# A change to a kernel

A Trainium2 kernel in raw Bass. Each change is traced through the code before it is run; then its result is given, and at the end why.

## The inputs

From the reference program:

~~~python
D_MODEL = 1024
BATCH = 1
SEQ = 256
DEPTH = 2
HEAD_DIM = 64
GDN_WIDTH = 3 * D_MODEL // 8
CONV_WIDTH = D_MODEL // 4
FOX_WIDTH = D_MODEL - GDN_WIDTH - CONV_WIDTH
MIX_WIDTH = GDN_WIDTH + CONV_WIDTH + FOX_WIDTH
GDN_HEADS = GDN_WIDTH // HEAD_DIM
FOX_HEADS = FOX_WIDTH // HEAD_DIM
GDN_SHORT_CONV = 4
GDN_CHUNK = 64
CONV_KERNEL = 31
FOX_BLOCK = 128
FFN_DENSE = ((8 * D_MODEL // 3 + 127) // 128) * 128
N_EXPERTS = 8
TOP_K = 2
FFN_EXPERT = 7 * D_MODEL // 2
MOE_BLOCK = 128
N_DENSE = (DEPTH + 1) // 2
N_MOE = DEPTH // 2
DEEPNORM_ALPHA = (2 * DEPTH) ** 0.25
DEEPNORM_BETA = (8 * DEPTH) ** -0.25
LN_EPS = 1e-5
NORM_EPS = 1e-6
IN_SIZES = (GDN_WIDTH, GDN_WIDTH, GDN_WIDTH, GDN_HEADS, GDN_HEADS, GDN_WIDTH,
            2 * CONV_WIDTH,
            FOX_WIDTH, FOX_WIDTH, FOX_WIDTH, FOX_HEADS)
IN_COLS = sum(IN_SIZES)
DEPTH_2 = 1
CHUNK = 64
Q_BLOCK = 128
A_HEADS = 8
A_HEAD_DIM = 64
A_WIDTH = A_HEADS * A_HEAD_DIM
IDX_HEADS = 4
IDX_DIM = 64
TOPK_MAX = 256
def setup_inputs(seed=0):
    out = dict(first_inputs(seed))
    for name, value in second_inputs(seed + 1).items():
        if name != "x":
            out[name + "_2"] = value
    return out
def setup_inputs(seed=0):
    import zlib
    import numpy as np
    out = dict(_drawn_inputs(seed))
    spreads = {}
    factors = {'gdn_norm_w': 3.026,
     'cnv_dw_b': 3.656,
     'cnv_ln_g': 3.473,
     'cnv_ln_b': 7.7,
     'ffn1_norm_2': 4.639,
     'mix_norm_2': 3.427,
     'a_q_gain_2': 8.0,
     'a_k_gain_2': 8.0,
     'ssm_lambda_re_2': 64.0,
     'ssm_lambda_im_2': 27.8,
     'ssm_log_dt_2': 30.232,
     'ssm_b_re_2': 39.816,
     'ssm_b_im_2': 40.448,
     'ssm_c_re_2': 40.36,
     'ssm_c_im_2': 39.4,
     'mem_norm_2': 8.0,
     'm_q_gain_2': 8.0,
     'm_k_gain_2': 8.0,
     'ffn2_norm_2': 7.118,
     'final_norm_2': 7.762,
     'rel_bias_2': 4.414}
    for name, (base, spread) in spreads.items():
        noise = np.random.default_rng([zlib.crc32(name.encode()), seed]).standard_normal(out[name].shape)
        drawn = base * np.exp(spread * noise) if base else spread * noise
        out[name] = jnp.asarray(drawn.astype(out[name].dtype))
    for name, factor in factors.items():
        out[name] = (out[name] * factor).astype(out[name].dtype)
    return out
~~~

## The kernel

This version passes the check below. Parts that the changes do not touch are left out, as marked.

~~~python
from contextlib import ExitStack
import numpy as np
import concourse.bass as bass
from concourse import mybir
F32 = mybir.dt.float32
F32R = mybir.dt.float32r
I32 = mybir.dt.int32
ALU = mybir.AluOpType
ACT = mybir.ActivationFunctionType
AX_X = mybir.AxisListType.X
P = 128
D = 1024
T = 256
TT = T // P
DT = D // P
DEPTH = 2
ALPHA = float((2 * DEPTH) ** 0.25)
LN_EPS, NORM_EPS = 1e-5, 1e-6
HD = 64
GW, CW, XW = 384, 256, 384
H = GW // HD
HP = H // 2
# ... lines 23 to 29 left out
C_QKV, C_DECAY, C_GATE = 0, 1152, 1164
C_GLUA, C_GLUB, C_FQ, C_FV, IN_COLS = 1548, 1804, 2060, 2828, 3218
PROJ = [(C_DECAY, 198, "tokA"), (C_FV, 195, "tokC"), (C_FV + 195, 195, "tokC")]
# ... lines 33 to 41 left out
LEVELS = 6
NEG = -1.0e30
HEADS1 = DEPTH * H
AH, IH, MH = 8, 4, 4
# ... lines 46 to 98 left out
    at, out = 0, {}
# ... lines 100 to 113 left out
        self.eng, self.sem, self.n = eng, sem, 0
    def do(self, ins):
        self.n += 1
        ins.then_inc(self.sem, 1)
    def settle(self):
        self.eng.wait_ge(self.sem, self.n)
class Ring:
    def __init__(self, data, loaded, used, hi_done, lo_done, shift=0):
        self.data, self.loaded, self.used, self.shift = data, loaded, used, shift
        self.hi_done, self.lo_done = hi_done, lo_done
        self.before = None
# ... lines 125 to 162 left out
def two_block_kernel(nc, a, out):
    CO, CONST_W = constant_offsets()
    with ExitStack() as ctx:
# ... lines 166 to 179 left out
        def sem(name):
            if name not in S:
                S[name] = ctx.enter_context(nc.semaphore(name))
            return S[name]
        bank = [ctx.enter_context(nc.psum_tensor(f"bank{i}", [P, 512], F32)) for i in range(8)]
        def bk(i, *dims):
            n = int(np.prod(dims))
            v = bank[i][:, 0:n]
            if len(dims) == 2:
                v = v.rearrange("p (a b) -> p a b", a=dims[0])
            if len(dims) == 3:
                v = v.rearrange("p (a b c) -> p a b c", a=dims[0], b=dims[1])
            return v
        consts = sb("consts_sb", [P, CONST_W])
        def const(name, k=0, w=None):
            o, width = CO[name]
            w = w or width
            return consts[:, o + k * w:o + (k + 1) * w]
        ident, ones, half = const("ident"), const("ones"), const("half")
# ... lines 199 to 207 left out
        cln = sb("cln", [P, DEPTH, 2, CW])
# ... lines 209 to 213 left out
        arena = sb("arena", [P, ARENA])
        class Area:
            def __init__(self, at=0):
                self.at = at
            def __call__(self, *dims):
                n = int(np.prod(dims))
                v = arena[:, self.at:self.at + n]
                self.at += n
                if self.at > ARENA:
                    raise ValueError(self.at)
                names = "abcd"[:len(dims)]
                if len(dims) > 1:
                    v = v.rearrange("p (" + " ".join(names) + ") -> p " + " ".join(names),
                                    **{k: d for k, d in zip(names[:-1], dims[:-1])})
                return v
# ... lines 229 to 240 left out
        ar = Area()
        mixed = ar(TT, D)
        tokA, tokC = ar(TT, 396), ar(TT, 390)
        at_qkv_raw = ar.at
        qkv_raw = ar(9, 3 + T)
        qkv = ar(9, T)
        fqk = ar(6, T)
        uraw = ar(2, TAPS - 1 + T)
        sigb = ar(2, T)
        uconv = sigb
        at_gm = ar.at
        GM, GU = ar(TT, H, P), ar(TT, H, P)
        X, Y = GM, GU
# ... lines 254 to 265 stand in the diff
        sq = Zs
        rn = Cl[0].rearrange("p a b c -> p (a b c)").rearrange("p (a b) -> p a b", a=6)
        def ffn_buffers(which, at, silu):
            ar = Area(at)
            return (silu, ar(2, TT, FC), split_parts(f"hT_hi{which}", "arena", ar.at, 2, 2, T),
                    split_parts(f"hT_lo{which}", "arena", ar.at + 4 * T, 2, 2, T))
        ar = Area()
# ... lines 273 to 287 left out
        ss12, rr12 = sm(TT * H), sm(TT * H)
        bst, mv, std, rstd = sm(TT, 2, 6), sm(TT, 2), sm(TT), sm(TT)
        fneg, fsum, frec = sm(H, TT), sm(H, TT), sm(H, TT)
# ... lines 291 to 296 left out
        ar = Area()
# ... lines 298 to 304 left out
        bias = ar(AH, 3 * P)
# ... lines 306 to 320 left out
        over = Area(at_q)
# ... lines 322 to 345 left out
        def bc(ap, axis, n):
            v = ap.unsqueeze(axis)
            shape = list(v.shape)
            shape[axis] = n
            return v.broadcast_to(shape)
# ... lines 351 to 361 left out
        def pick(h):
            return slice(HD * (h % 2), HD * (h % 2) + HD)
        proj_on_act = [m for m in range(len(PROJ)) if m != GLUA_LOAD]
        def act_proj(l, m):
            return l * len(proj_on_act) + proj_on_act.index(m) + 1
# ... lines 367 to 458 left out
        def _(pool):
# ... lines 460 to 467 left out
            def mixer(l):
                pool.wait_ge(sem("logs_ready"), l + 1)
                for j in range(TT):
                    nc.gpsimd.tensor_tensor(four(GM[:, j]), bc(bc(const("gt64"), 1, HP), 1, 2), bc4(gs[:, j, 0:H], P), ALU.mult).then_inc(sem("masked_logs"), 1)
                    nc.gpsimd.tensor_tensor(four(GU[:, j]), bc(bc(const("le64"), 1, HP), 1, 2), bc4(gs[:, j, 0:H], P), ALU.mult).then_inc(sem("masked_logs"), 1)
                for j in range(TT):
                    nc.gpsimd.tensor_tensor(GF[:, j], bc(const("gt256", j, T), 1, H), bc(gs[:, j, H:2 * H], 2, T), ALU.mult).then_inc(sem("masked_forget"), 1)
                for j in range(TT):
                    pool.wait_ge(sem("gdn_act"), 12 * l + 1 + 2 * (j + 1))
                    nc.gpsimd.tensor_tensor(four(Dm[:, j]), four(Dm[:, j]), bc4(beta[:, j], P), ALU.mult).then_inc(sem("decay_beta"), 1)
                for j in range(TT):
                    pool.wait_ge(sem("gdn_act"), 12 * l + 5 + 2 * (j + 1))
                    nc.gpsimd.tensor_tensor(DTm[:, j], DTm[:, j], bc(const("le64"), 1, H), ALU.mult).then_inc(sem("decay_causal"), 1)
                for n in range(LEVELS):
                    for j in range(TT):
                        if n == 0:
                            pool.wait_ge(sem("lower_ready"), l * 4 + 2 * (j + 1))
                        if n >= 2:
                            pool.wait_ge(sem("inv_z"), l * 24 + (n - 2) * 4 + 4)
                        if n == 2:
                            pool.wait_ge(sem("inv_upd"), l * 24 + 4)
                        nc.gpsimd.tensor_tensor(Cl[n % 2][:, j], Lm[:, j], bc(const("lvl", n, P), 1, H), ALU.mult).then_inc(sem("coupling"), 1)
# ... lines 490 to 496 left out
            def states_parameters():
                g, tt = nc.gpsimd, nc.gpsimd.tensor_tensor
                pool.wait_ge(sem("params2_loaded"), 16 * 16)
                g.tensor_copy(relb_bc[0:32], bc(relb[0:32, :], 2, P)).then_inc(sem("pool_stage"), 1)
# ... lines 501 to 557 left out
            nc.gpsimd.tensor_copy(prow2[R2_LDT:R2_LDT + NS, :].rearrange("j (q p) -> j q p", q=2), bc(log_dt[0:NS, :], 2, HD)).then_inc(sem("dt_spread"), 1)
# ... lines 559 to 590 left out
            for j, (o, w) in enumerate(((0, P), (P, T))):
                first = 255 - P * j
                src = bass.AP(tensor=toep.tensor, offset=first, ap=[[511, P], [P * 512, AH], [1, w]])
                pool.dma_start(bias[:, :, o:o + w], src).then_inc(sem("bias_loaded"), 16)
            pool.wait_ge(sem("bias_loaded"), 32)
            pool.wait_ge(sem("dve_stage"), stage("keys_chosen"))
            for h in range(AH):
                nc.gpsimd.tensor_tensor(bias[:, h, :], bias[:, h, :], score, ALU.add).then_inc(sem("bias_ready"), 1)
# ... lines 599 to 601 left out
        def _(pe):
# ... lines 603 to 616 left out
            def mixer(l):
# ... lines 618 to 622 left out
                for m, (c, w, kind) in enumerate(PROJ):
                    ring.arrived(pe, n0 + m)
                    if m >= 4:
                        if m - 4 == GLUA_LOAD:
                            pe.wait_ge(sem("glu_ready"), l + 1)
                        else:
                            pe.wait_ge(sem("proj_act"), act_proj(l, m - 4))
# ... lines 630 to 653 left out
                for m in range(8):
                    j, hb, tr = m % 4 // 2, m % 2, m // 4
                    if m >= 3:
                        pe.wait_ge(sem("gdn_act"), 12 * l + m - 2)
                    src = (GU if tr else GM)[:, j, 3 * hb:3 * hb + 3, :].rearrange("p a b -> p (a b)")
                    mm(bk(4 + (m + 1) % 4, 384), const("gt64") if tr else const("le64"), src, start=True, stop=True).then_inc(sem("gdn_psum"), 1)
                for m in range(3):
# ... lines 661 to 666 stand in the diff
                for m, (t0, j) in enumerate([(3, 0), (3, 1), (6, 0), (6, 1)]):
# ... lines 668 to 674 stand in the diff
                        pe.wait_ge(sem("kv_scaled"), 6 * l + (2, 4, 5, 6)[m % 4])
                    for t in range(3):
                        h = 2 * t + hb
                        i = mm(bk(m % 4 + (0 if tr else 4), 3, P)[:, t], qkv[pick(h), 3 + h // 2, P * j:P * j + P],
                               qkv[pick(h), (0 if tr else 3) + h // 2, P * j:P * j + P], start=True, stop=True)
                    i.then_inc(sem("kk_psum"), 1)
                for n in range(LEVELS):
                    for g in range(4):
                        j, hb = g // 2, g % 2
# ... lines 684 to 691 left out
                        i.then_inc(sem("inv_z"), 1)
                    if n == 0:
                        continue
                    for g in range(4):
                        j, hb = g // 2, g % 2
                        pe.wait_ge(sem("inv_zs"), 4 * (5 * l + n - 1) + g + 1)
# ... lines 698 to 702 left out
                        for t in range(3):
                            h = 3 * hb + t
                            i = mm(bk(5 + 2 * (g % 2), 3, P)[:, t], X[:, j, h], Zs[:, j, h], start=True, stop=True)
                        i.then_inc(sem("inv_xy"), 1)
                pe.wait_ge(sem("inv_upd"), 4 * 6 * (l + 1))
                pe.wait_ge(sem("kv_scaled"), 6 * (l + 1))
                for j in range(TT):
                    for h in range(H):
                        i = mm(bk(j, H, HD)[:, h], Y[:, j, slot(h)], vb[:, j, HD * h:HD * h + HD], start=True, stop=True)
                    i.then_inc(sem("uw_psum"), 1)
                    for h in range(H):
# ... lines 714 to 719 stand in the diff
                    if n:
                        pe.wait_ge(sem("o_ready"), 4 * l + n)
                    for h in range(H):
                        i = mm(bk(4 + h % 2, HP, HD)[r, h // 2], wT[pick(h), j, h // 2, r], S_st[pick(h), h // 2, :], start=True, stop=True)
                    i.then_inc(sem("ws_psum"), 1)
                    for h in range(H):
                        mm(bk(2 + h % 2, HP, HD)[r, h // 2], qkv[pick(h), h // 2, P * j + CHUNK * (n % 2):P * j + CHUNK * (n % 2) + CHUNK], S_st[pick(h), h // 2, :], start=True, stop=True)
                    pe.wait_ge(sem("vnew_ready"), 2 * (4 * l + n + 1))
                    for h in range(H):
                        i = mm(bk(6, HP, HD)[pick(h), h // 2], kend[r, j, HD * h:HD * h + HD], u_sb[r, j, HD * h:HD * h + HD], start=True, stop=True)
                    i.then_inc(sem("supd_psum"), 1)
# ... lines 731 to 778 stand in the diff
                    n = n0 + len(PROJ) + m
                    ring.arrived(pe, n)
                    wt = ring.slot(n).rearrange("p (k c) -> p k c", k=DT)
                    for j in range(TT):
                        for k in range(DT):
# ... lines 784 to 837 left out
            def moe():
# ... lines 839 to 848 left out
                mm(bank[5][:, 2 * E:3 * E], ones, sel[:, 1], start=False, stop=True).then_inc(sem("pe_stage"), 1)
# ... lines 850 to 886 left out
            def prepare():
                pe.wait_ge(sem("params2_loaded"), 16 * 16)
                pe.wait_ge(sem("dt_spread"), 1)
                nc.tensor.transpose(bank[4][:, 0:ROWS2], prow2[0:ROWS2, :], ident[0:ROWS2, 0:ROWS2]).then_inc(sem("pcol_psum"), 1)
            def prepare_more():
# ... lines 892 to 902 left out
                for h in range(AH):
                    if h >= 2:
                        pe.wait_ge(sem("toep_act"), h - 1)
                    mm(bank[5 + h % 2][:, :], relb_bc[0:32, h, :], const("hot")[0:32, :], start=True, stop=True).then_inc(sem("toep_psum"), 1)
# ... lines 907 to 913 left out
            def branches():
# ... lines 915 to 949 left out
                for h in range(IH):
                    q = [qiT[pick(h), h // 2, P * j:P * j + P] for j in range(TT)]
                    mm(bank[4 + h][:, 0:P], q[0], kiT[pick(h), 0:P], start=True, stop=True)
                    mm(bank[4 + h][:, P:3 * P], q[1], kiT[pick(h), :], start=True, stop=True).then_inc(sem("idx_psum"), 1)
# ... lines 954 to 985 left out
                def scores(h):
                    b = 4 + h % 2
                    if h >= AH + 2:
                        pe.wait_ge(sem("head_p"), 2 * (HEADS1 + h - 1))
                    elif h >= 2:
                        pe.wait_ge(sem("head_biased"), HEADS1 + h - 1)
                    if h < AH:
                        mm(bank[b][:, 0:P], qaT[pick(h), h // 2, 0:P], kaT[pick(h), 0:P], start=True, stop=True)
                        i = mm(bank[b][:, P:3 * P], qaT[pick(h), h // 2, P:T], kaT[pick(h), :], start=True, stop=True)
                    else:
                        g = h - AH
                        for j in range(TT):
                            i = mm(bk(b, 2, T)[:, j], qmT[pick(g), g // 2, P * j:P * j + P], mkT[pick(g), g // 2, :], start=True, stop=True)
                    i.then_inc(sem("head_scores"), 1)
                def turn_p(h):
                    pe.wait_ge(sem("head_p"), 2 * (HEADS1 + h + 1))
                    if h >= 2:
                        pe.wait_ge(sem("head_pT"), HEADS1 + h - 1)
                    for t in range(3 if h < AH else 4):
                        i = nc.tensor.transpose(bk(6 + h % 2, 4, P)[:, t], ap_[h % 2][:, P * t:P * t + P], ident)
                    i.then_inc(sem("head_pT_psum"), 1)
                def weigh(h):
                    pe.wait_ge(sem("head_pT"), HEADS1 + h + 1)
                    pt = apT[h % 2]
                    if h < AH:
                        vv = [kva[:, j, HD:] for j in range(TT)]
                        mm(bk(2, AH, HD)[:, h], pt[:, 0:P], vv[0], start=True, stop=True)
                        mm(bk(3, AH, HD)[:, h], pt[:, P:2 * P], vv[0], start=True, stop=False)
                        i = mm(bk(3, AH, HD)[:, h], pt[:, 2 * P:3 * P], vv[1], start=False, stop=True)
                    else:
                        g = h - AH
                        if g == 0:
                            pe.wait_ge(sem("y_read"), 2)
                        for j in range(TT):
                            for k in range(TT):
                                i = mm(bk(j, MH, HD)[:, g], pt[:, P * (2 * j + k):P * (2 * j + k + 1)], mkv[:, k, T + HD * g:T + HD * g + HD], start=k == 0, stop=k == 1)
                    i.then_inc(sem("head_o"), 1)
# ... lines 1023 to 1031 left out
                pe.wait_ge(sem("head_pT"), HEADS1 + AH + MH)
# ... lines 1033 to 1091 left out
        def _(act):
            def a_(o, i, f, inc, **kw):
                nc.scalar.activation(o, i, f, **kw).then_inc(sem(inc), 1)
# ... lines 1095 to 1110 left out
            def high(f, at, r=0):
                f.ring.arrived(act, f.n0 + at, r)
                nc.scalar.activation(f.hi_slot(f.n0 + at), f.ring.slot(f.n0 + at), ACT.Copy).then_inc(f.ring.hi_done, 1)
# ... lines 1114 to 1148 left out
            def mixer(l):
# ... lines 1150 to 1191 left out
                for m in range(3):
                    act.wait_ge(sem("short_silu"), 9 * l + 2 * m + 2)
                    a_(sq.rearrange("p a b c -> p (a b c)")[:, 512 * m:512 * m + 512].rearrange("p (a b) -> p a b", a=2),
                       qkv[:, 2 * m:2 * m + 2, :], ACT.Square, "qk_squares")
                act.wait_ge(sem("gdn_psum"), 12 * l + 1)
                a_(eg[:, :, :], bk(4, TT, 24), ACT.Exp, "gdn_act")
                for m in range(8):
                    j, hb, tr = m % 4 // 2, m % 2, m // 4
                    act.wait_ge(sem("gdn_psum"), 12 * l + m + 2)
                    a_((DTm if tr else Dm)[:, j, 3 * hb:3 * hb + 3, :], bk(4 + (m + 1) % 4, 3, P), ACT.Exp, "gdn_act")
# ... lines 1202 to 1224 stand in the diff
                        act.wait_ge(sem("head_pT_psum"), H * l + h - 1)
                    a_(fp[h % 2][:, 0:P], fs[h % 2][:, 0:P], ACT.Exp, "head_p", bias=fneg[:, h, 0:1], accum_out=fsum[:, h, 0:1])
                    a_(fp[h % 2][:, P:3 * P], fs[h % 2][:, P:3 * P], ACT.Exp, "head_p", bias=fneg[:, h, 1:2], accum_out=fsum[:, h, 1:2])
                weights(0)
                for h in range(H):
                    if h + 1 < H:
                        weights(h + 1)
                    act.wait_ge(sem("head_pT_psum"), H * l + h + 1)
# ... lines 1233 to 1238 stand in the diff
                    high((ffn, experts)[l], at)
                norm_std(2 * l)
                (split_xT, xT_out)[l](3 * l + 2)
            def moe():
                f = experts
                act.wait_ge(sem("router_max"), 1)
                for j in range(TT):
                    a_(ex[:, j], lgt[:, j], ACT.Exp, "router_exp", bias=m1[:, j:j + 1])
# ... lines 1247 to 1298 left out
            def branches():
# ... lines 1300 to 1347 left out
                def weights(h):
                    act.wait_ge(sem("head_max"), HEADS1 + h + 1)
                    if h >= 2:
                        act.wait_ge(sem("head_pT_psum"), HEADS1 + h - 1)
# ... lines 1352 to 1360 left out
                for h in range(AH + MH):
                    if h + 1 < AH + MH:
                        weights(h + 1)
                    act.wait_ge(sem("head_pT_psum"), HEADS1 + h + 1)
                    if h >= 2:
                        act.wait_ge(sem("head_o"), HEADS1 + h - 1)
# ... lines 1367 to 1387 left out
            for l in range(DEPTH):
# ... lines 1389 to 1396 left out
                act.dma_start(cln[:, l, 0, :], a["cnv_ln_g"][l].partition_broadcast(P)).then_inc(ld, 16)
                act.dma_start(cln[:, l, 1, :], a["cnv_ln_b"][l].partition_broadcast(P)).then_inc(ld, 16)
# ... lines 1399 to 1424 left out
        def _(dve):
            v = nc.vector
            st = Steps(dve, sem("dve_steps"))
            def xT_out(u, scale=None, actT=actT, banks=(0, 1, 2, 3)):
                for b in (1, 3):
# ... lines 1430 to 1432 left out
                    else:
                        st.do(v.tensor_scalar(actT[:, 2 * b, :], bk(banks[b], 2, T)[:, 0], scale(2 * b), None, ALU.mult))
                        v.tensor_scalar(actT[:, 2 * b + 1, :], bk(banks[b], 2, T)[:, 1], scale(2 * b + 1), None, ALU.mult).then_inc(sem("xT_dve"), 1)
# ... lines 1436 to 1445 left out
            def low(f, at, r=0):
                dve.wait_ge(f.ring.hi_done, f.m0 + at + 1 + r * 6)
                w = f.ring.slot(f.n0 + at)
                v.tensor_tensor(f.lo_slot(f.n0 + at), w, f.hi_slot(f.n0 + at), ALU.subtract).then_inc(f.ring.lo_done, 1)
# ... lines 1450 to 1514 left out
            def mixer(l):
# ... lines 1516 to 1532 left out
                dve.wait_ge(sem("proj_act"), act_proj(l, 2))
# ... lines 1534 to 1541 left out
                v.tensor_tensor(gs[:, :, :], s1[:, :, :], bc(hpar[:, l, 12:24], 1, TT), ALU.mult).then_inc(sem("logs_ready"), 1)
                for t in range(9):
                    ld = 3 + t // 2
                    dve.wait_ge(sem("proj_act"), act_proj(l, ld))
# ... lines 1546 to 1554 left out
                dve.wait_ge(sem("proj_act"), act_proj(l, GLUA_LOAD - 1))
                v.tensor_tensor(uraw[:, :, TAPS - 1:], bk(GLUA_LOAD % 4, 2, T), sigb[:, :, :], ALU.mult).then_inc(sem("glu_ready"), 1)
                dve.wait_ge(sem("glu_ready"), l + 1)
                for k in range(TAPS):
                    if k:
                        st.settle()
                    for t in range(2):
                        if k == 0:
                            i = v.tensor_scalar(uconv[:, t, :], uraw[:, t, 0:T], taps(l, 0, t), pcol[:, l, R_DWB + t:R_DWB + t + 1], ALU.mult, ALU.add)
                        else:
                            i = v.scalar_tensor_tensor(uconv[:, t, :], uraw[:, t, k:k + T], taps(l, k, t), uconv[:, t, :], ALU.mult, ALU.add)
# ... lines 1566 to 1577 stand in the diff
                st.settle()
                for p in range(2):
                    for q in range(2):
                        st.do(v.tensor_copy(eglp[HD * q:HD * q + HD, :, p, :], eg[HD * q:HD * q + HD, :, 12 + 6 * p + q:18 + 6 * p:2]))
                for j in range(TT):
                    dve.wait_ge(sem("kv_tok"), 4 * l + j + 1)
                    kt = bk(j, H, HD)
                    v.tensor_tensor(kbe[:, j].rearrange("p (h d) -> p h d", h=H), kt, bc(cb[:, j], 2, HD), ALU.mult).then_inc(sem("kv_scaled"), 1)
                    v.tensor_tensor(kend[:, j].rearrange("p (h d) -> p h d", h=H), kt, bc(eg[:, j, 6:12], 2, HD), ALU.mult).then_inc(sem("kv_scaled"), 1)
                for j in range(TT):
                    dve.wait_ge(sem("kv_tok"), 4 * l + 2 + j + 1)
                    v.tensor_tensor(vb[:, j].rearrange("p (h d) -> p h d", h=H), bk(2 + j, H, HD), bc(beta[:, j], 2, HD), ALU.mult).then_inc(sem("kv_scaled"), 1)
                for m in range(4):
                    j, hb = m // 2, m % 2
                    dve.wait_ge(sem("kk_psum"), 8 * l + m + 1)
                    dve.wait_ge(sem("decay_beta"), 2 * l + j + 1)
                    v.tensor_tensor(Lm[:, j, 3 * hb:3 * hb + 3, :], bk(4 + m, 3, P), Dm[:, j, 3 * hb:3 * hb + 3, :], ALU.mult).then_inc(sem("lower_ready"), 1)
                for m in range(4):
                    j, hb = m // 2, m % 2
                    dve.wait_ge(sem("kk_psum"), 8 * l + 4 + m + 1)
                    dve.wait_ge(sem("decay_causal"), 2 * l + j + 1)
                    v.tensor_tensor(AT[:, j, 3 * hb:3 * hb + 3, :], bk(m, 3, P), DTm[:, j, 3 * hb:3 * hb + 3, :], ALU.mult).then_inc(sem("intra_ready"), 1)
                for n in range(LEVELS):
                    for g in range(4):
                        j, hb = g // 2, g % 2
                        hs = slice(3 * hb, 3 * hb + 3)
                        if n == 0:
                            dve.wait_ge(sem("inv_z"), 24 * l + g + 1)
                            st.do(v.tensor_tensor(X[:, j, hs, :], bc(ident, 1, 3), Cl[0][:, j, hs, :], ALU.subtract))
                            v.tensor_tensor(Y[:, j, hs, :], bc(ident, 1, 3), bk(g, 3, P), ALU.subtract).then_inc(sem("inv_upd"), 1)
# ... lines 1608 to 1611 left out
                        v.tensor_tensor(Y[:, j, hs, :], Y[:, j, hs, :], bk(5 + 2 * (g % 2), 3, P), ALU.subtract).then_inc(sem("inv_upd"), 1)
                v.tensor_copy(S_st[:, :, :], S_st[:, :, :]).then_inc(sem("state_ready"), 1)
                dve.wait_ge(sem("uw_act"), 4 * (l + 1))
                for n in range(4):
# ... lines 1616 to 1619 left out
                    for q in range(2):
                        uq = u_sb[r, j, :].rearrange("p (t q d) -> p q t d", q=2, d=HD)[:, q]
                        v.tensor_tensor(uq, uq, bk(4 + q, HP, HD)[r], ALU.subtract).then_inc(sem("vnew_ready"), 1)
                    dve.wait_ge(sem("supd_psum"), 4 * l + n + 1)
                    st.do(v.tensor_tensor(S_st[:, :, :], S_st[:, :, :], bc(eglp[:, j, p, :], 2, HD), ALU.mult))
                    for q in range(2):
# ... lines 1626 to 1631 stand in the diff
                dve.wait_ge(sem("gate_silu"), l + 1)
                for j in range(TT):
# ... lines 1634 to 1639 stand in the diff
                dve.wait_ge(sem("o_std"), l + 1)
                st.do(v.reciprocal(rr12[:, :], rr12[:, :]))
                st.settle()
                for j in range(TT):
                    m3 = mixed[:, j, 0:GW].rearrange("p (h d) -> p h d", h=H)
# ... lines 1645 to 1681 stand in the diff
                xT_out(3 * l + 1, lambda t: pcol[:, l, R_MIX + t:R_MIX + t + 1])
                for at in range(2):
                    low((ffn, experts)[l], at)
                for m in range(OUT_LOADS):
                    dve.wait_ge(ring.used, n0 + len(PROJ) + m + 1)
                    xs = x[:, :, FC * m:FC * m + FC]
# ... lines 1688 to 1694 left out
            def moe():
# ... lines 1696 to 1699 left out
                v.tensor_reduce(m1[:, :], lgt[:, :, :], AX_X, ALU.max, negate=True).then_inc(sem("router_max"), 1)
# ... lines 1701 to 1737 left out
                def choose(it):
# ... lines 1739 to 1741 left out
                    v.tensor_scalar(Pm[:, 1, :], const("iota"), poscol[:, 1:2], None, ALU.is_equal).then_inc(sem("perm_ready"), 1)
                def weigh(it):
                    v.tensor_copy(gcol[:, :], gate.rearrange("p j a e -> p j (a e)")[:, :, bass.ds(it, 1)].rearrange("p j o -> p (j o)")).then_inc(sem("gcol_ready"), 1)
                    dve.wait_ge(sem("gcol_ready"), it + 1)
                    v.tensor_scalar(PG[:, 0, :], Pm[:, 0, :], gcol[:, 0:1], None, ALU.mult)
                    v.tensor_scalar(PG[:, 1, :], Pm[:, 1, :], gcol[:, 1:2], None, ALU.mult).then_inc(sem("pg_ready"), 1)
# ... lines 1748 to 1824 left out
            def lambda_inverse():
# ... lines 1826 to 1829 left out
                v.reciprocal(q26[15][:, :], lam2[:, 0, :]).then_inc(sem("dve_stage"), 1)
# ... lines 1831 to 1836 left out
            def keys_norm():
# ... lines 1838 to 1841 left out
                v.tensor_reduce(ssq[:, 0:TT * MH].rearrange("p (j h) -> p j h", j=TT), mk_sq.rearrange("p j (h d) -> p j h d", d=HD), AX_X, ALU.add).then_inc(sem("dve_stage"), 1)
# ... lines 1843 to 1851 left out
            def branches():
# ... lines 1853 to 1858 left out
                v.tensor_reduce(ssq.rearrange("p (j h) -> p j h", j=TT), hbuf[:, :, 0:832].rearrange("p j (h d) -> p j h d", d=HD), AX_X, ALU.add).then_inc(sem("dve_stage"), 1)
# ... lines 1860 to 1922 left out
                for h in range(AH + MH):
                    dve.wait_ge(sem("head_scores"), HEADS1 + h + 1)
                    if h >= 2:
                        dve.wait_ge(sem("head_p"), 2 * (HEADS1 + h - 1))
                    if h < AH:
                        dve.wait_ge(sem("bias_ready"), h + 1)
                        v.tensor_tensor(al[h % 2], bk(4 + h % 2, 3 * P), bias[:, h, :], ALU.add).then_inc(sem("head_biased"), 1)
                        dve.wait_ge(sem("head_biased"), HEADS1 + h + 1)
                        st.do(v.tensor_reduce(aneg[:, h, 0:1], al[h % 2][:, 0:P], AX_X, ALU.max, negate=True))
                        v.tensor_reduce(aneg[:, h, 1:2], al[h % 2][:, P:3 * P], AX_X, ALU.max, negate=True).then_inc(sem("head_max"), 1)
                    else:
                        v.tensor_reduce(aneg[:, h, :], bk(4 + h % 2, TT, T), AX_X, ALU.max, negate=True).then_inc(sem("head_max"), 1)
                    if h == AH + 1:
                        op(v.reciprocal(arec[:, 0:AH], asum[:, 0:AH]))
                        dve.wait_ge(sem("head_o"), HEADS1 + AH)
# ... lines 1938 to 1942 left out
                dve.wait_ge(sem("head_p"), 2 * (HEADS1 + AH + MH))
                op(v.reciprocal(arec[:, AH:], asum[:, AH:]))
                dve.wait_ge(sem("head_o"), HEADS1 + AH + MH)
# ... lines 1946 to 2031 left out
~~~

## The check

Each version is built for the chip and then run in the instruction-level simulator with its race detector on. The run must end, and the outputs must be finite and agree with the reference within bounds. A version can fail by a data race, a semaphore race, a deadlock, NaN or inf, wrong values, a read of memory that it has not written, or a refusal by the build. The simulator fills memory that was never written with NaN and refuses most reads of bytes that still belong to an earlier tile. The race detector takes semaphore waits and drains, with what follows from them, as order. Queue order serves between TensorE's matmuls and transposes, except in the row-tile case below; on another engine it does not order a compute instruction's write after an earlier compute instruction's read, whatever the distance. It also counts as data races, when nothing orders them, two engines on one PSUM bank and 32-partition quadrant, reads included; two matmuls from different row tiles of one tiling mode into one bank and quadrant; and two Pool instructions in which different Q7 cores both read or both write the same 16 partitions, the cores being counted from each operand's start partition. A wait on an engine's compute instruction covers its earlier compute instructions. Most reads of SBUF or PSUM bytes last written under another tensor's name are refused, padding included.

## Change 1, to the kernel above

~~~diff
--- before.py
+++ after.py
@@ -254,12 +254,13 @@
         Dm, DTm = ar(TT, H, P), ar(TT, H, P)
         Lm, AT = Dm, DTm
         Cl = [ar(TT, H, P) for _ in range(2)]
+        at_cl = ar.at - TT * H * P
         Zs = ar(TT, H, P)
         kend, vb = ar(TT, GW), ar(TT, GW)
         GF = ar(TT, H, T)
         over = Area(at_qkv_raw)
         kbe, u_sb, wT = over(TT, GW), over(TT, GW), over(TT, HP, P)
-        over = Area(at_gm)
+        over = Area(at_cl)
         fs, fp, fpT = ([over(3 * P) for _ in range(2)] for _ in range(3))
         S_st = ar(HP, HD)
         oq = ar(GW)
@@ -661,6 +662,43 @@
                     pe.wait_ge(sem("gdn_act"), 12 * l + 6 + m)
                     pe.wait_ge(sem("qk_squares"), 3 * l + m + 1)
                     mm(bk(4 + (m + 9) % 4, 512), half, sq.rearrange("p a b c -> p (a b c)")[:, 512 * m:512 * m + 512], start=True, stop=True).then_inc(sem("gdn_psum"), 1)
+                pe.wait_ge(sem("masked_forget"), 2 * (l + 1))
+                pe.wait_ge(sem("gdn_act"), 12 * (l + 1))
+                pe.wait_ge(sem("proj_act"), act_proj(l, len(PROJ) - 1))
+                def scores(h):
+                    b = 4 + h % 2
+                    if h >= 2:
+                        pe.wait_ge(sem("head_biased"), H * l + h - 1)
+                    q = [fqk[pick(h), h // 2, P * j:P * j + P] for j in range(TT)]
+                    k = fqk[pick(h), 3 + h // 2, :]
+                    mm(bank[b][:, 0:P], q[0], k[:, 0:P], start=True, stop=False)
+                    mm(bank[b][:, 0:P], const("le"), GF[:, 0, h, 0:P], start=False, stop=True)
+                    mm(bank[b][:, P:3 * P], q[1], k, start=True, stop=False)
+                    mm(bank[b][:, P:3 * P], ones, GF[:, 0, h, :], start=False, stop=False)
+                    mm(bank[b][:, P:3 * P], const("le"), GF[:, 1, h, :], start=False, stop=True).then_inc(sem("head_scores"), 1)
+                def turn_p(h):
+                    pe.wait_ge(sem("head_p"), 2 * (H * l + h + 1))
+                    if h >= 2:
+                        pe.wait_ge(sem("head_pT"), H * l + h - 1)
+                    for t in range(3):
+                        i = nc.tensor.transpose(bk(6 + h % 2, 3, P)[:, t], fp[h % 2][:, P * t:P * t + P], ident)
+                    i.then_inc(sem("head_pT_psum"), 1)
+                def weigh(h):
+                    pe.wait_ge(sem("head_pT"), H * l + h + 1)
+                    v = [tokC[:, j, HD * h:HD * h + HD] for j in range(TT)]
+                    pt = fpT[h % 2]
+                    mm(bk(2, H, HD)[:, h], pt[:, 0:P], v[0], start=True, stop=True)
+                    mm(bk(3, H, HD)[:, h], pt[:, P:2 * P], v[0], start=True, stop=False)
+                    mm(bk(3, H, HD)[:, h], pt[:, 2 * P:3 * P], v[1], start=False, stop=True).then_inc(sem("head_o"), 1)
+                scores(0)
+                for h in range(H):
+                    if h + 1 < H:
+                        scores(h + 1)
+                    turn_p(h)
+                    if h:
+                        weigh(h - 1)
+                weigh(H - 1)
+                pe.wait_ge(sem("fox_done"), l + 1)
                 pe.wait_ge(sem("qk_normed"), l + 1)
                 pe.wait_ge(sem("glu_ready"), l + 1)
                 pe.wait_ge(sem("proj_act"), act_proj(l, len(PROJ) - 1))
@@ -668,7 +706,6 @@
                     for t in range(3):
                         i = nc.tensor.transpose(bk(m, 3, P)[:, t], qkv[:, t0 + t, P * j:P * j + P], ident)
                     i.then_inc(sem("kv_tok"), 1)
-                pe.wait_ge(sem("gdn_act"), 12 * (l + 1))
                 for m in range(8):
                     j, hb, tr = m % 4 // 2, m % 2, m // 4
                     if tr:
@@ -714,6 +751,11 @@
                         i = mm(bk(2 + j, HP, P)[pick(h), h // 2], kbe[:, j, HD * h:HD * h + HD], Y[:, j, slot(h)], start=True, stop=True)
                     i.then_inc(sem("uw_psum"), 1)
                 pe.wait_ge(sem("uw_act"), 4 * (l + 1))
+                pe.wait_ge(sem("conv_done"), l + 1)
+                for j in range(TT):
+                    for t in range(2):
+                        i = nc.tensor.transpose(bk(j, 2, P)[:, t], uconv[:, t, P * j:P * j + P], ident)
+                    i.then_inc(sem("conv_tok"), 1)
                 for n in range(4):
                     j, r = n // 2, slice(CHUNK * (n % 2), CHUNK * (n % 2) + CHUNK)
                     pe.wait_ge(sem("state_ready"), 5 * l + n + 1)
@@ -731,48 +773,7 @@
                     for h in range(H):
                         i = mm(bk(7, H, HD)[r, h], AT[r, j, slot(h), r], u_sb[r, j, HD * h:HD * h + HD], start=True, stop=True)
                     i.then_inc(sem("o_psum"), 1)
-                pe.wait_ge(sem("conv_done"), l + 1)
-                for j in range(TT):
-                    for t in range(2):
-                        i = nc.tensor.transpose(bk(j, 2, P)[:, t], uconv[:, t, P * j:P * j + P], ident)
-                    i.then_inc(sem("conv_tok"), 1)
-                pe.wait_ge(sem("masked_forget"), 2 * (l + 1))
-                pe.wait_ge(sem("o_ready"), 4 * (l + 1))
-                def scores(h):
-                    b = 4 + h % 2
-                    if h >= 2:
-                        pe.wait_ge(sem("head_biased"), H * l + h - 1)
-                    q = [fqk[pick(h), h // 2, P * j:P * j + P] for j in range(TT)]
-                    k = fqk[pick(h), 3 + h // 2, :]
-                    mm(bank[b][:, 0:P], q[0], k[:, 0:P], start=True, stop=False)
-                    mm(bank[b][:, 0:P], const("le"), GF[:, 0, h, 0:P], start=False, stop=True)
-                    mm(bank[b][:, P:3 * P], q[1], k, start=True, stop=False)
-                    mm(bank[b][:, P:3 * P], ones, GF[:, 0, h, :], start=False, stop=False)
-                    mm(bank[b][:, P:3 * P], const("le"), GF[:, 1, h, :], start=False, stop=True).then_inc(sem("head_scores"), 1)
-                def turn_p(h):
-                    pe.wait_ge(sem("head_p"), 2 * (H * l + h + 1))
-                    if h >= 2:
-                        pe.wait_ge(sem("head_pT"), H * l + h - 1)
-                    for t in range(3):
-                        i = nc.tensor.transpose(bk(6 + h % 2, 3, P)[:, t], fp[h % 2][:, P * t:P * t + P], ident)
-                    i.then_inc(sem("head_pT_psum"), 1)
-                def weigh(h):
-                    pe.wait_ge(sem("head_pT"), H * l + h + 1)
-                    if h == 0:
-                        pe.wait_ge(sem("conv_ln"), 2 * (l + 1))
-                    v = [tokC[:, j, HD * h:HD * h + HD] for j in range(TT)]
-                    pt = fpT[h % 2]
-                    mm(bk(2, H, HD)[:, h], pt[:, 0:P], v[0], start=True, stop=True)
-                    mm(bk(3, H, HD)[:, h], pt[:, P:2 * P], v[0], start=True, stop=False)
-                    mm(bk(3, H, HD)[:, h], pt[:, 2 * P:3 * P], v[1], start=False, stop=True).then_inc(sem("head_o"), 1)
-                scores(0)
-                for h in range(H):
-                    if h + 1 < H:
-                        scores(h + 1)
-                    turn_p(h)
-                    if h:
-                        weigh(h - 1)
-                weigh(H - 1)
+                pe.wait_ge(sem("conv_out"), l + 1)
                 transpose_x(3 * l + 1, mixed, (sem("mixed_ready"), l + 1))
                 actT_arrived(3 * l + 1)
                 for m in range(OUT_LOADS):
@@ -1202,23 +1203,6 @@
                 for m in range(3):
                     act.wait_ge(sem("gdn_psum"), 12 * l + m + 10)
                     a_(rn[:, 2 * m:2 * m + 2, :], bk(4 + (m + 9) % 4, 2, T), ACT.Sqrt, "gdn_act", bias=NORM_EPS)
-                a_(tokA[:, :, 12:396], tokA[:, :, 12:396], ACT.Silu, "gate_silu")
-                for n in range(1, LEVELS):
-                    for g in range(4):
-                        j, hb = g // 2, g % 2
-                        act.wait_ge(sem("inv_z"), 24 * l + 4 * n + g + 1)
-                        a_(Zs[:, j, 3 * hb:3 * hb + 3, :], bk(g, 3, P), ACT.Copy, "inv_zs")
-                for j in range(TT):
-                    act.wait_ge(sem("uw_psum"), 4 * l + 2 * j + 1)
-                    a_(u_sb[:, j, :], bk(j, GW), ACT.Copy, "uw_act")
-                    act.wait_ge(sem("uw_psum"), 4 * l + 2 * j + 2)
-                    a_(wT[:, j], bk(2 + j, HP, P), ACT.Copy, "uw_act")
-                act.wait_ge(sem("o_sumsq"), l + 1)
-                a_(rr12[:, :], ss12[:, :], ACT.Sqrt, "o_std", scale=1.0 / HD, bias=NORM_EPS)
-                act.wait_ge(sem("conv_var"), l + 1)
-                a_(std[:, 0:TT], mv[:, :, 1], ACT.Sqrt, "conv_std", bias=LN_EPS)
-                act.wait_ge(sem("conv_normed"), l + 1)
-                a_(mixed[:, :, GW:GW + CW], mixed[:, :, GW:GW + CW], ACT.Silu, "conv_out")
                 def weights(h):
                     act.wait_ge(sem("head_max"), H * l + h + 1)
                     if h >= 2:
@@ -1233,6 +1217,23 @@
                     if h >= 2:
                         act.wait_ge(sem("head_o"), H * l + h - 1)
                     a_(fpT[h % 2], bk(6 + h % 2, 384), ACT.Copy, "head_pT")
+                a_(tokA[:, :, 12:396], tokA[:, :, 12:396], ACT.Silu, "gate_silu")
+                for n in range(1, LEVELS):
+                    for g in range(4):
+                        j, hb = g // 2, g % 2
+                        act.wait_ge(sem("inv_z"), 24 * l + 4 * n + g + 1)
+                        a_(Zs[:, j, 3 * hb:3 * hb + 3, :], bk(g, 3, P), ACT.Copy, "inv_zs")
+                for j in range(TT):
+                    act.wait_ge(sem("uw_psum"), 4 * l + 2 * j + 1)
+                    a_(u_sb[:, j, :], bk(j, GW), ACT.Copy, "uw_act")
+                    act.wait_ge(sem("uw_psum"), 4 * l + 2 * j + 2)
+                    a_(wT[:, j], bk(2 + j, HP, P), ACT.Copy, "uw_act")
+                act.wait_ge(sem("conv_var"), l + 1)
+                a_(std[:, 0:TT], mv[:, :, 1], ACT.Sqrt, "conv_std", bias=LN_EPS)
+                act.wait_ge(sem("o_sumsq"), l + 1)
+                a_(rr12[:, :], ss12[:, :], ACT.Sqrt, "o_std", scale=1.0 / HD, bias=NORM_EPS)
+                act.wait_ge(sem("conv_normed"), l + 1)
+                a_(mixed[:, :, GW:GW + CW], mixed[:, :, GW:GW + CW], ACT.Silu, "conv_out")
                 xT_out(3 * l + 1, lambda t: pcol[:, l, R_MIX + t:R_MIX + t + 1])
                 act.wait_ge(sem("mixed_ready"), l + 1)
                 for at in range(2):
@@ -1566,12 +1567,31 @@
                         if (k, t) != (TAPS - 1, 1):
                             st.do(i)
                 i.then_inc(sem("conv_done"), 1)
-                for m in range(3):
-                    dve.wait_ge(sem("gdn_act"), 12 * l + 10 + m)
-                    st.do(v.reciprocal(rn[:, 2 * m:2 * m + 2, :], rn[:, 2 * m:2 * m + 2, :]))
-                st.settle()
-                st.do(v.scalar_tensor_tensor(qkv[:, 0:3, :], qkv[:, 0:3, :], HD ** -0.5, rn[:, 0:3, :], ALU.mult, ALU.mult))
-                v.tensor_tensor(qkv[:, 3:6, :], qkv[:, 3:6, :], rn[:, 3:6, :], ALU.mult).then_inc(sem("qk_normed"), 1)
+                for h in range(H):
+                    dve.wait_ge(sem("head_scores"), H * l + h + 1)
+                    if h >= 2:
+                        dve.wait_ge(sem("head_p"), 2 * (H * l + h - 1))
+                    v.tensor_tensor(fs[h % 2], bk(4 + h % 2, 384), const("foxmask"), ALU.add).then_inc(sem("head_biased"), 1)
+                    dve.wait_ge(sem("head_biased"), H * l + h + 1)
+                    st.do(v.tensor_reduce(fneg[:, h, 0:1], fs[h % 2][:, 0:P], AX_X, ALU.max, negate=True))
+                    v.tensor_reduce(fneg[:, h, 1:2], fs[h % 2][:, P:3 * P], AX_X, ALU.max, negate=True).then_inc(sem("head_max"), 1)
+                    if h < 3:
+                        dve.wait_ge(sem("gdn_act"), 12 * l + 10 + h)
+                        st.do(v.reciprocal(rn[:, 2 * h:2 * h + 2, :], rn[:, 2 * h:2 * h + 2, :]))
+                    elif h == 3:
+                        st.settle()
+                        st.do(v.scalar_tensor_tensor(qkv[:, 0:3, :], qkv[:, 0:3, :], HD ** -0.5, rn[:, 0:3, :], ALU.mult, ALU.mult))
+                    elif h == 4:
+                        v.tensor_tensor(qkv[:, 3:6, :], qkv[:, 3:6, :], rn[:, 3:6, :], ALU.mult).then_inc(sem("qk_normed"), 1)
+                dve.wait_ge(sem("head_p"), 2 * H * (l + 1))
+                st.do(v.reciprocal(frec[:, :, :], fsum[:, :, :]))
+                st.settle()
+                dve.wait_ge(sem("head_o"), H * (l + 1))
+                for j in range(TT):
+                    i = v.tensor_tensor(mixed[:, j, GW + CW:].rearrange("p (h d) -> p h d", h=H), bk(2 + j, H, HD), bc(frec[:, :, j], 2, HD), ALU.mult)
+                    if j == 0:
+                        st.do(i)
+                i.then_inc(sem("fox_done"), 1)
                 dve.wait_ge(sem("qk_normed"), l + 1)
                 dve.wait_ge(sem("act_gate"), 3 * l + 3)
                 st.do(v.tensor_tensor(cb[:, :, :], beta[:, :, :], eg[:, :, 0:6], ALU.mult))
@@ -1626,6 +1646,13 @@
                         st.do(v.tensor_tensor(oq[r].rearrange("p (t q d) -> p q t d", q=2, d=HD)[:, q], bk(2 + q, HP, HD)[r], bc(eg[r, j, q:6:2], 2, HD), ALU.mult))
                     st.settle()
                     v.tensor_tensor(S_st[:, :, :], S_st[:, :, :], bk(6, HP, HD), ALU.add).then_inc(sem("state_ready"), 1)
+                    if n == 1:
+                        dve.wait_ge(sem("conv_tok"), 2 * (l + 1))
+                        for jt in range(TT):
+                            st.do(v.bn_stats(bst[:, jt, 0, :], bk(jt, CW)))
+                        st.settle()
+                        st.do(v.bn_aggr(mv[:, 0, :], bst[:, 0, 0, :]))
+                        v.bn_aggr(mv[:, 1, :], bst[:, 1, 0, :]).then_inc(sem("conv_var"), 1)
                     dve.wait_ge(sem("o_psum"), 4 * l + n + 1)
                     v.tensor_tensor(mixed[r, j, 0:GW], oq[r], bk(7, GW)[r], ALU.add).then_inc(sem("o_ready"), 1)
                 dve.wait_ge(sem("o_ready"), 4 * (l + 1))
@@ -1634,6 +1661,15 @@
                     st.do(v.tensor_tensor(kbe[:, j, :], mixed[:, j, 0:GW], mixed[:, j, 0:GW], ALU.mult))
                 st.settle()
                 v.tensor_reduce(ss12[:, :], kbe.rearrange("p j (h d) -> p (j h) d", h=H), AX_X, ALU.add).then_inc(sem("o_sumsq"), 1)
+                dve.wait_ge(sem("conv_std"), l + 1)
+                st.do(v.reciprocal(rstd[:, 0:TT], std[:, 0:TT]))
+                st.settle()
+                for j in range(TT):
+                    v.tensor_scalar(mixed[:, j, GW:GW + CW], bk(j, CW), mv[:, j, 0:1], rstd[:, j:j + 1], ALU.subtract, ALU.mult).then_inc(sem("conv_ln"), 1)
+                dve.wait_ge(sem("conv_ln"), 2 * (l + 1))
+                st.do(v.tensor_tensor(mixed[:, :, GW:GW + CW], mixed[:, :, GW:GW + CW], bc(cln[:, l, 0, :], 1, TT), ALU.mult))
+                st.settle()
+                v.tensor_tensor(mixed[:, :, GW:GW + CW], mixed[:, :, GW:GW + CW], bc(cln[:, l, 1, :], 1, TT), ALU.add).then_inc(sem("conv_normed"), 1)
                 for j in range(TT):
                     m3 = mixed[:, j, 0:GW].rearrange("p (h d) -> p h d", h=H)
                     st.do(v.tensor_tensor(m3, m3, bc(nrmw[:, l, :], 1, H), ALU.mult))
@@ -1645,37 +1681,7 @@
                     st.do(v.tensor_tensor(m3, m3, bc(rr12[:, H * j:H * j + H], 2, HD), ALU.mult))
                 st.settle()
                 for j in range(TT):
-                    st.do(v.tensor_tensor(mixed[:, j, 0:GW], mixed[:, j, 0:GW], tokA[:, j, 12:396], ALU.mult))
-                dve.wait_ge(sem("conv_tok"), 2 * (l + 1))
-                for j in range(TT):
-                    st.do(v.bn_stats(bst[:, j, 0, :], bk(j, CW)))
-                st.settle()
-                st.do(v.bn_aggr(mv[:, 0, :], bst[:, 0, 0, :]))
-                v.bn_aggr(mv[:, 1, :], bst[:, 1, 0, :]).then_inc(sem("conv_var"), 1)
-                dve.wait_ge(sem("conv_std"), l + 1)
-                st.do(v.reciprocal(rstd[:, 0:TT], std[:, 0:TT]))
-                st.settle()
-                for j in range(TT):
-                    v.tensor_scalar(mixed[:, j, GW:GW + CW], bk(j, CW), mv[:, j, 0:1], rstd[:, j:j + 1], ALU.subtract, ALU.mult).then_inc(sem("conv_ln"), 1)
-                dve.wait_ge(sem("conv_ln"), 2 * (l + 1))
-                st.do(v.tensor_tensor(mixed[:, :, GW:GW + CW], mixed[:, :, GW:GW + CW], bc(cln[:, l, 0, :], 1, TT), ALU.mult))
-                st.settle()
-                v.tensor_tensor(mixed[:, :, GW:GW + CW], mixed[:, :, GW:GW + CW], bc(cln[:, l, 1, :], 1, TT), ALU.add).then_inc(sem("conv_normed"), 1)
-                for h in range(H):
-                    dve.wait_ge(sem("head_scores"), H * l + h + 1)
-                    if h >= 2:
-                        dve.wait_ge(sem("head_p"), 2 * (H * l + h - 1))
-                    v.tensor_tensor(fs[h % 2], bk(4 + h % 2, 384), const("foxmask"), ALU.add).then_inc(sem("head_biased"), 1)
-                    dve.wait_ge(sem("head_biased"), H * l + h + 1)
-                    st.do(v.tensor_reduce(fneg[:, h, 0:1], fs[h % 2][:, 0:P], AX_X, ALU.max, negate=True))
-                    v.tensor_reduce(fneg[:, h, 1:2], fs[h % 2][:, P:3 * P], AX_X, ALU.max, negate=True).then_inc(sem("head_max"), 1)
-                dve.wait_ge(sem("head_p"), 2 * H * (l + 1))
-                st.do(v.reciprocal(frec[:, :, :], fsum[:, :, :]))
-                st.settle()
-                dve.wait_ge(sem("head_o"), H * (l + 1))
-                dve.wait_ge(sem("conv_out"), l + 1)
-                for j in range(TT):
-                    i = v.tensor_tensor(mixed[:, j, GW + CW:].rearrange("p (h d) -> p h d", h=H), bk(2 + j, H, HD), bc(frec[:, :, j], 2, HD), ALU.mult)
+                    i = v.tensor_tensor(mixed[:, j, 0:GW], mixed[:, j, 0:GW], tokA[:, j, 12:396], ALU.mult)
                     if j == 0:
                         st.do(i)
                 i.then_inc(sem("mixed_ready"), 1)
~~~

### Trace

1. The hunks in order.
 - Layout: `at_cl` is new, and `fs`, `fp`, `fpT` move from `at_gm` to `at_cl`.
 - TensorE: `scores`, `turn_p`, `weigh` move ahead of `kv_tok`, using banks 4 to 7 and 2, 3. A `fox_done` wait is new, and `gdn_act` 12(l+1) is waited earlier.
 - TensorE: the `conv_tok` transposes (banks 0, 1) move ahead of the four-step state loop. A `conv_out` wait is added, and the `o_ready` 4(l+1) and `conv_ln` waits are removed.
 - ScalarE: the fox weights come before `gate_silu`, `inv_zs` and `uw_act`; `conv_std` comes before `o_std`.
 - VectorE: the fox loop follows the conv taps, with the `rn` and `qkv` norm folded in; `bn_stats` sits at n == 1; conv LN precedes the GDN norm; `mixed_ready` moves to the gate product.

2. Which bytes do the fox buffers cover? `Cl` is two pieces of 2·6·128 = 1536 elements. `at_cl = ar.at - TT * H * P` is therefore the start of `Cl[1]`. Six pieces of 384 make 2304: `fs` 0–767, `fp` 768–1535, `fpT` 1536–2303. So `fs` and `fp` fill `Cl[1]` exactly, and `fpT` fills the first half of `Zs`, which is also `sq`. `rn` lies in `Cl[0]` and is untouched. `over` is a separate Area, so `S_st = ar(HP, HD)` keeps its address and the arena does not grow.

3. Does `fpT` overwrite `sq` while it is being read? TensorE reads `sq` for gdn_psum 12l+10..12. ScalarE waits `12 * l + m + 10` for each before its Sqrt, all ahead of the first `head_pT` Copy. These reads are over.

4. Does a later user of `Cl[1]` or `Zs` collide with the fox? Pool writes `Cl[1]` at n = 1, after waiting `lower_ready` at n = 0. VectorE's `lower_ready` follows its waits on `head_p` 2H(l+1) and `head_o` H(l+1). The last `head_o` follows every `turn_p` read of `fp`; `head_p` follows ScalarE's reads of `fs`; VectorE's own reduces come before `lower_ready`. ScalarE writes `Zs` after `inv_z`, which TensorE raises after all `weigh` reads of `fpT`. For l = 1, VectorE's first `fs` write waits `head_scores` 7, by which time TensorE has finished layer 0's inversion. The write waits cover each reuse.

5. Are the fox inputs there early enough? `GF` is behind `masked_forget` 2(l+1), whose Pool loop needs only `logs_ready`. `tokC` comes from the projections behind `act_proj(l, len(PROJ) - 1)`. The conversion lines for `fqk` are left out; the printed wait covers all projection work on ScalarE. Whether VectorE fills any of `fqk` cannot be seen; the lines shown before the taps wait `proj_act` on VectorE for t in range(9), which fits qkv alone.

6. PSUM banks during the fox. Scores use bank 4 + h%2 and `turn_p` banks 6 + h%2. Their earlier readers are ScalarE's exponentials and Sqrts, done at gdn_act 12(l+1): 1 + 8 + 3 = 12. At h = 2 the bank-4 rewrite waits head_biased 6l+1, after head 0's read. `weigh` needs banks 2 and 3. Could VectorE still be reading `bk(GLUA_LOAD % 4)`, since TensorE's `glu_ready` wait now follows? `weigh(0)` waits head_pT, which ScalarE raises after head_max, which VectorE raises after that GLU product. That chain orders it.

 Matmul flags: each score group in a bank ends before the next start. Bank 3's group per head closes with `stop=True` before the following head starts. K = 64 matmuls of parity 0 go to bank 4 and parity 1 to bank 5, so the two row tiles do not meet in one bank.

7. After the fox: `kv_tok` writes banks 0 to 3 and kk banks 4 to 7. `fox_done` follows VectorE's reads of 2 and 3, and its `head_o` wait implies ScalarE's reads of 6 and 7 are done. VectorE's reads of 4 and 5 precede it. No PSUM access is loose here.

8. VectorE fox loop by hand, l = 0. h = 0: head_scores 1, `fs[0]`, head_biased 1, two reduces, gdn_act 10, reciprocal of `rn[:, 0:2]`. h = 1 and 2 take gdn_act 11 and 12. At h = 2 `fs[0]` is rewritten after head_p 2, which followed head_max 1, so both its own reduces and ScalarE's reads are finished. h = 3: `st.settle()` covers three reciprocals, then `qkv[:, 0:3]` is scaled. h = 4 scales `qkv[:, 3:6]` and raises `qk_normed`. h = 5 has no extra. ScalarE's Square reads of `qkv` precede gdn_act 12. TensorE touches `qkv` only behind `qk_normed`. The `frec` reciprocal is settled before use, and `fox_done` rises once per layer.

9. Is there a cycle? TensorE's score 0 needs gdn_act 12, proj_act and masked_forget. ScalarE reaches its Sqrts without any fox signal and then waits head_max 1, which VectorE gives after the taps. VectorE needs gdn_act 10 to 12, already raised. In the h loop TensorE's score(h+1) comes before turn_p(h), and ScalarE's weights(h+1) before its head_pT copy; at h = 2 its wait is head_pT_psum 1, from turn_p(0). At h = 5, `weigh(4)` then `weigh(5)` end it. `gate_silu` now comes after the fox, and its reader `dve.wait_ge(sem("gate_silu"), l + 1)` is after the state loop. No cycle shows. The `act_gate` increments are in left-out lines; no moved block contains them.

10. Do banks 0 and 1 keep the conv transposes? They are written after uw_act 4(l+1), which ends ScalarE's reads. `uconv` is complete behind `conv_done`. The state loop writes 4, 5 (ws), 2, 3 (q·S), 6 and 7, never 0 or 1. VectorE reads them at n = 1 after `conv_tok` 2(l+1), and again for `conv_ln`. TensorE's next writes wait `conv_out`, which follows conv_normed and hence conv_ln.

11. Statistics: both `bn_stats` are settled before `bn_aggr`. ScalarE's `std` waits conv_var, and VectorE's wait on `conv_std` also covers the `mv` writes. ScalarE needs conv_var (n = 1) before o_sumsq (after n = 3), the order in which VectorE produces them. The new order removes a possible block: VectorE waits conv_std before o_std, and ScalarE issues them so.

12. `mixed`: the squares are settled before `m3` is multiplied in place. The gate product follows a settle; j = 0 goes through `st.do`, j = 1 raises `mixed_ready`. That signal covers VectorE's GDN and fox columns, while ScalarE's Silu columns need `conv_out`, which TensorE now waits itself. The removed `o_ready` 4(l+1) wait: VectorE's reads of banks 2, 3, 6 and 7 are before `mixed_ready`, which is handed to `transpose_x`. The removed `conv_ln` wait is not needed: `weigh` writes banks 2 and 3, while the `conv_ln` instructions read banks 0 and 1, whose next writes by TensorE wait `conv_out`.

13. Remaining uncertainty: the sync queue and any prefetch into the arena are left out, so a load gated by an old fox signal cannot be examined. `fs` leaving the `at_gm` area only removes an overlap with `X` and `Y`, and new arena writes stay inside `Cl[1]` and `Zs`.

14. Weighing: no fault is found in the printed lines. The riskiest new access is `fpT` over `sq` and later `Zs`, closed by `act.wait_ge(sem("gdn_psum"), 12 * l + m + 10)` ahead of it and the `inv_z` wait behind it. The forecast is that the version will pass, with the hidden queues as the residual risk.

Verdict before the run: it passes the check (chance of passing: 85 in 100).

### Result

The version passed the check.

## Why change 1 passed

A near version read memory that it had not written, or went out of bounds:

~~~text
RuntimeError: Attempt to read data for sbuf tensor arena (id: 20) accessed memory that's partially uninitialized
~~~

From that version to this one:

~~~diff
--- before.py
+++ after.py
@@ -1649,6 +1649,6 @@
                     if n == 1:
                         dve.wait_ge(sem("conv_tok"), 2 * (l + 1))
-                        for j in range(TT):
-                            st.do(v.bn_stats(bst[:, j, 0, :], bk(j, CW)))
+                        for jt in range(TT):
+                            st.do(v.bn_stats(bst[:, jt, 0, :], bk(jt, CW)))
                         st.settle()
                         st.do(v.bn_aggr(mv[:, 0, :], bst[:, 0, 0, :]))
~~~

The near version breaks in the new statistics block inside VectorE's state loop. That loop uses `j` and `r`, with the same values as the TensorE twin, which sets `j, r = n // 2, slice(CHUNK * (n % 2), CHUNK * (n % 2) + CHUNK)` (VectorE's own line is left out, but the lines after it use the same names). After the block comes `v.tensor_tensor(mixed[r, j, 0:GW], oq[r], bk(7, GW)[r], ALU.add)`.

At n = 1, j must be 0 and r is rows 64 to 127. `for jt in range(TT):` keeps j at 0. In the near version `for j in range(TT):` leaves j = 1, since a Python loop rebinds the name, so the result goes to `mixed[64:128, 1]`. Rows 64 to 127 of `mixed[:, 0, 0:GW]` are then unwritten; n = 3 merely overwrites the misplaced block.

The next reader, the square `mixed[:, j, 0:GW], mixed[:, j, 0:GW]` into `kbe`, covers all 128 rows at j = 0. That is likely the read in the message, which names `arena` and "partially uninitialized" but no instruction. The deciding rule is Python scoping, in the code; the message supplies the check on unwritten bytes.

On a chip. No chip run of this version is shown, and a pass in the simulator leaves that open.

The trace in hindsight. The forecast was right. The trace closed the overlays and waits, steps 2 to 10, but never tested the index that decides the near version. Step 10 says VectorE "reads them at n = 1" and step 11 that the statistics are settled; neither asks which j the following `mixed[r, j, 0:GW]` uses.

Step 11 is false in "removes a possible block": VectorE raises both `conv_var` and `o_sumsq` before it waits `conv_std`, so either ScalarE order could proceed. Step 7 names too few banks for kk: `bk(m % 4 + (0 if tr else 4), 3, P)` puts its last four groups in banks 0 to 3, behind the `kv_scaled` waits, so the step's conclusion still holds.

Steps 5, 9 and 13 rested on left-out lines (`fqk`'s fill, `act_gate`, the sync queue); the pass settles these doubts for this simulator run.

To carry over. When a block with its own loop is moved inside an unrolled Python loop, check that its loop variable does not rebind a name that later lines of the outer body still index with.
